# Transformer stack with FFN, HGRN, FoX, convolution and compressed-block sparse attention

A Trainium2 kernel in raw Bass, and a series of changes to it. Each change is traced through the code, then its result is given.

The kernel runs a list of stages over 256 tokens: gated feed-forward stages alternate with mixers, and the `kv` stage prepares keys, values and compressed blocks for `nsa`. The weights of the chunks are loaded on the sync queue and split into high and low parts, the tensor engine multiplies them chunk by chunk into PSUM banks, and the scalar and vector engines read the banks out. Mixer data lives in one `arena` whose column ranges are reused from stage to stage, and small preparation jobs are kept in `tasks` and issued during the first chunk of a feed-forward stage. Order comes from counters: each engine or DMA stream has a semaphore, `mark` returns a point on it, and `wait` holds an engine until that point. Inside the feed-forward loop the waits advance by the mark counts given in `per`.

## The inputs

The reference program's inputs, by name, type and shape:

~~~text
x: float32 [1, 256, 1024]
norm_g: float32 [2, 3, 1024]
ffn_w_in: float32 [2, 2, 1024, 5632]
ffn_w_out: float32 [2, 2, 2816, 1024]
hg_w_in: float32 [1, 1024, 4096]
hg_lb_logits: float32 [1, 1024]
hg_out_norm_g: float32 [1, 128]
hg_w_out: float32 [1, 1024, 1024]
fox_w_in: float32 [1, 1024, 4112]
fox_b_f: float32 [1, 16]
fox_q_norm_g: float32 [1, 64]
fox_k_norm_g: float32 [1, 64]
fox_w_out: float32 [1, 1024, 1024]
ffn1_norm_2: float32 [2, 1024]
ffn1_w_in_2: float32 [2, 1024, 5632]
ffn1_w_out_2: float32 [2, 2816, 1024]
mix_norm_2: float32 [2, 1024]
ffn2_norm_2: float32 [2, 1024]
ffn2_w_in_2: float32 [2, 1024, 5632]
ffn2_w_out_2: float32 [2, 2816, 1024]
conv_w_in_2: float32 [1, 1024, 3072]
conv_w_2: float32 [1, 3, 1024]
conv_w_out_2: float32 [1, 1024, 1024]
attn_w_q_2: float32 [1, 1024, 1072]
attn_q_norm_2: float32 [1, 64]
attn_w_o_2: float32 [1, 1024, 1024]
kv_norm_2: float32 [1024]
w_kv_2: float32 [1024, 1536]
k_norm_2: float32 [3, 64]
cmp_pe_k_2: float32 [32, 64]
cmp_pe_v_2: float32 [32, 64]
cmp_w1_k_2: float32 [2048, 128]
cmp_w2_k_2: float32 [128, 64]
cmp_w1_v_2: float32 [2048, 128]
cmp_w2_v_2: float32 [128, 64]
rel_bias_2: float32 [32, 16]
~~~

## The kernel

This version passes the check below. Parts that the changes do not touch are left out, as marked.

~~~python
from contextlib import ExitStack
import numpy as np
import concourse.bass as bass
import concourse.mybir as mybir
from concourse.alu_op_type import AluOpType as ALU
ACT = mybir.ActivationFunctionType
AX = mybir.AxisListType
F32 = mybir.dt.float32
F32R = mybir.dt.float32r
I32 = mybir.dt.int32
P = 128
D = 1024
KT = D // P
T = 256
NT = T // P
D_FF = 2816
FC = 256
NCH = D_FF // FC
CW = 512
EPS = 1e-6
NEG = -1e30
MIN_GATE = 1e-30
HG_HEADS = 8
FOX_HEADS = NSA_HEADS = 16
DH = 64
GROUPS = 4
CMP_BLOCK, CMP_STRIDE = 32, 16
NC_CMP = (T - CMP_BLOCK) // CMP_STRIDE + 1
NB_CMP = CMP_STRIDE
N_BUCKETS, MAX_EXACT, MAX_DISTANCE = 32, 16, 4096
REL_ROWS = N_BUCKETS + 1
REL_W = 512
ARENA = 14336
G_NORM = 0
G_FFN1, G_MIX, G_FFN2 = 48, 64, 80
G_KV = 96
G_CONV = 104
G_LB = 128
G_FOXQ, G_FOXK, G_NSAQ, G_KN = 136, 137, 138, 139
G_PE = 142
G_ROWS = 174
class Loop:
    def __init__(self, n, per):
        self.n, self.per, self.var = n, per, None
# ... lines 45 to 47 left out
class Counter:
    def __init__(self, prog, name, step=1):
        self.prog, self.step, self.n = prog, step, 0
        self.sem = prog.stack.enter_context(prog.nc.semaphore(name))
        self.name = name
        prog.counters.append(self)
    def mark(self, ins):
        ins.then_inc(self.sem, self.step)
        self.n += 1
        return Point(self, self.n, self.prog.loop)
# ... lines 58 to 61 left out
    def mark(self, ins):
        return self.done.mark(ins)
    def wait(self, *points, fixed=False):
        cur = self.prog.loop
        for p in points:
            if p is None:
                continue
            c, k = p.counter, p.k
            if p.loop is not None and p.loop is not cur:
                k += (p.loop.n - 1) * p.loop.per.get(c.name, 0)
            moves = cur is not None and not fixed and cur.per.get(c.name, 0) > 0
            if not moves and self.met.get(c.name, 0) >= k:
                continue
            before = self.pending.get(c)
            assert before is None or before[0] == moves, c.name
            self.pending[c] = (moves, max(k, before[1] if before else 0))
    def flush(self):
        return self.eng
# ... lines 80 to 90 left out
class Program:
    def __init__(self, nc, stack):
# ... lines 93 to 96 left out
        self.sp = Engine(self, nc.sync, "sp")
        self.pool = Engine(self, nc.gpsimd, "pool")
    def repeat(self, n, per, body):
        et = mybir.EngineType
# ... lines 101 to 110 left out
class Kernel:
    def __init__(self, nc, stack, t):
        self.nc, self.stack, self.t = nc, stack, t
        g = self.g = Program(nc, stack)
        self.pe, self.act, self.dve, self.sp, self.pool = g.pe, g.act, g.dve, g.sp, g.pool
        sb = self.sb
        self.x = sb("x_tok", [P, NT, D])
        self.xt_hi = sb("xt_hi", [P, KT, T], F32R)
        self.xt_lo = sb("xt_lo", [P, KT, T], F32R)
        self.xg = sb("xt_full", [P, 2, CW])
        self.raw = sb("raw_in", [P, 2, KT // 2, CW])
        self.raw_out = sb("raw_out", [P, FC // P, D])
        self.w_hi = sb("w_hi", [P, 2, KT, CW], F32R)
        self.w_lo = sb("w_lo", [P, 2, KT, CW], F32R)
        self.wo_hi = sb("wo_hi", [P, FC // P, D], F32R)
        self.wo_lo = sb("wo_lo", [P, FC // P, D], F32R)
        self.silu = sb("silu", [P, NT, FC])
        self.h = sb("h_tok", [P, NT, FC])
        self.ht_hi = sb("ht_hi", [P, FC // P * NT, P], F32R)
        self.ht_lo = sb("ht_lo", [P, FC // P * NT, P], F32R)
        self.ident = sb("ident", [P, P])
        self.gains = sb("gains", [P, G_ROWS])
        self.rstd = sb("rstd", [P, NT])
        self.diag = sb("diag", [P, NT, P])
        self.sq_junk = sb("sq_junk", [P, CW])
        self.hn = sb("row_sums", [P, NT, 8])
        self.masks = sb("masks", [P, 8, P], I32)
        self.rowmask = sb("rowmask", [P, NT + 8])
        self.og = sb("hg_gain", [P, P])[:]
        self.lbs = sb("lower_bound", [P, 2, KT])
        self.arena = sb("arena", [P, ARENA])
        self.small = sb("small", [P, 2, 5, 16])
        self.bank = [self.ps(f"bank{t}", [P, CW]) for t in range(2)]
        self.acc = [self.ps(f"acc{i}", [P, CW]) for i in range(4)]
        self.tr = [self.ps(f"tr{i}", [P, CW]) for i in range(2)]
        self.landed = [Counter(g, f"landed_{n}", 16) for n in ("a", "b", "out")]
        self.consts_in = Counter(g, "consts_in", 16)
        self.arena_in = Counter(g, "arena_in", 16)
        self.rel_in = Counter(g, "rel_in", 16)
        self.scratch = Counter(g, "scratch", 16)
        self.stored = Counter(g, "stored", 16)
        self.split_hi = [None, None, None]
        self.split_lo = [None, None, None]
        self.used = [None, None]
        self.w_ready = [[None, None], [None, None]]
        self.used_out = None
        self.par = 0
        self.bank_free = [None, None]
        self.acc_free = [None] * 4
        self.tr_free = [None, None]
        self.queue = []
# ... lines 162 to 165 left out
    def sb(self, name, shape, dt=F32):
        return self.stack.enter_context(self.nc.sbuf_tensor(name, shape, dt))
    def ps(self, name, shape):
        return self.stack.enter_context(self.nc.psum_tensor(name, shape, F32))
    def area(self, at, *shape, parts=P):
        n = int(np.prod(shape))
        assert at + n <= ARENA
        v = self.arena[0:parts, at:at + n]
        if len(shape) == 2:
            v = v.rearrange("p (a b) -> p a b", a=shape[0])
        elif len(shape) == 3:
            v = v.rearrange("p (a b c) -> p a b c", a=shape[0], b=shape[1])
        elif len(shape) == 4:
            v = v.rearrange("p (a b c d) -> p a b c d", a=shape[0], b=shape[1], c=shape[2])
        return v
    def a(self, out, src, func, *after, **kw):
        self.act.wait(*after)
        return self.act.mark(self.act.eng.activation(out, src, func, **kw))
    def tt(self, out, x, y, op, *after):
        self.dve.wait(*after)
        return self.dve.mark(self.dve.eng.tensor_tensor(out, x, y, op))
    def ts(self, out, x, s1, s2, op0, op1, *after):
        self.dve.wait(*after)
        if op1 is None:
            return self.dve.mark(self.dve.eng.tensor_scalar(out, x, s1, None, op0))
        return self.dve.mark(self.dve.eng.tensor_scalar(out, x, s1, s2, op0, op1))
# ... lines 192 to 197 left out
    def mm(self, out, lhs, rhs, *after, start=True, stop=True):
        self.pe.wait(*after)
        return self.pe.mark(self.pe.eng.matmul(out, lhs, rhs, start=start, stop=stop))
# ... lines 201 to 214 left out
    def prefetch(self, piece, par, parts, w=CW):
        sl = (slice(None), par, slice(piece * KT // 2, (piece + 1) * KT // 2), slice(0, w))
        self.splits = self.split_piece(piece, self.w_hi[sl], self.w_lo[sl], self.raw[:, piece, :, 0:w], parts,
                                       self.used[par], by_tile=bool(self.fill)) or []
    def prefetch_out(self, src, by_tile=False):
        return self.split_piece(2, self.wo_hi[:], self.wo_lo[:], self.raw_out[:], [(lambda r: r, src)],
                                None if by_tile else self.used_out, by_tile)
    def ffn_src(self, w_in, c):
        v = w_in.rearrange("(k p) (g n) -> p k g n", p=P, g=2)
        if not isinstance(c, int):
            c = self.sp.queue.snap(c)
        return lambda piece: [
            (lambda r, g=g: r[:, :, g * FC:(g + 1) * FC],
             v[:, piece * KT // 2:(piece + 1) * KT // 2, g, bass.ds(c * FC, FC)]) for g in range(2)]
    def mat_src(self, w, c0, wd=CW):
        v = w.rearrange("(k p) n -> p k n", p=P)
        return lambda piece: [(lambda r: r, v[:, piece * KT // 2:(piece + 1) * KT // 2, c0:c0 + wd])]
# ... lines 232 to 304 left out
    def norm(self, t):
        self.squares(t)
        return self.ts(self.diag[:, t, :], self.ident[:], self.rstd[:, t:t + 1], None, ALU.mult, None,
                       self.rms(t), self.diag_free[t])
    def to_xt(self, src, gain=None, normed=False, deferred=False, ready=None):
        pe, act, dve = self.pe, self.act, self.dve
        self.xt_ready = [[], []]
# ... lines 312 to 369 left out
    def take_task(self):
        if self.tasks:
            self.tasks.pop(0)()
    def finish_tasks(self):
        self.fill = None
        while self.tasks:
            self.tasks.pop(0)()
    def x_tile(self, t, k):
        return self.x[:, t, k * P:(k + 1) * P]
    def ffn(self, w_in, w_out, gain, last=False):
# ... lines 380 to 385 left out
        def read(t, point):
            act.wait(point)
            act.wait(rstd_at[t], fixed=True)
            act.wait(self.h_at[t])
            s = act.mark(act.eng.activation(self.silu[:, t, :], self.bank[t][:, 0:FC], ACT.Silu,
                                            scale=self.rstd[:, t:t + 1]))
            dve.wait(s, state["turned"])
            self.h_at[t] = dve.mark(dve.eng.scalar_tensor_tensor(
                self.h[:, t, :], self.bank[t][:, FC:2 * FC], self.rstd[:, t:t + 1], self.silu[:, t, :],
                ALU.mult, ALU.mult))
            self.bank_free[t] = self.h_at[t]
        def turn():
            pe.wait(*self.h_at, self.tr_free[0])
            for f in range(FC // P):
                for t in range(NT):
                    i = f * NT + t
                    ins = pe.eng.transpose(self.tr[0][:, i * P:(i + 1) * P],
                                           self.h[:, t, f * P:(f + 1) * P], self.ident[:])
            state["turned"] = pe.mark(ins)
            full = self.tr[0][:].rearrange("p (i n) -> p i n", n=P)
            act.wait(state["turned"], self.used_out)
            self.ht_hi_at = act.mark(act.eng.activation(self.ht_hi[:], full, ACT.Copy))
            dve.wait(self.ht_hi_at)
            self.ht_at = dve.mark(dve.eng.tensor_tensor(self.ht_lo[:], full, self.ht_hi[:].bitcast(F32),
                                                        ALU.subtract))
            self.tr_free[0] = self.ht_at
        def second(c, start, stop):
            pe.wait(self.ht_at, self.split_lo[2])
            for t in range(NT):
                for half in range(2):
                    a = 2 * t + half
                    if start:
                        pe.wait(self.acc_free[a])
                    cols = slice(half * CW, (half + 1) * CW)
                    for f in range(FC // P):
                        i = f * NT + t
                        mm = pe.eng.matmul
                        mm(self.acc[a][:], self.ht_hi[:, i, :], self.wo_hi[:, f, cols],
                           start=(start and f == 0), stop=False)
                        mm(self.acc[a][:], self.ht_hi[:, i, :], self.wo_lo[:, f, cols], start=False, stop=False)
                        ins = mm(self.acc[a][:], self.ht_lo[:, i, :], self.wo_hi[:, f, cols], start=False,
                                 stop=(stop and f == FC // P - 1))
                    if stop:
                        self.acc_at[a] = pe.mark(ins)
            self.used_out = self.acc_at[3] if stop else pe.mark(ins)
        def body(c, start=False):
            if not isinstance(c, int):
                c = self.sp.queue.snap(c)
            self.prefetch_out(w_out_v[c] if isinstance(c, int) else w_out_v[bass.ds(c, 1)].rearrange(
                "c p k n -> (c p) k n"))
            self.chunk(read, between=turn)
            second(c, start, False)
        self.acc_at = [None] * 4
        self.queue.insert(0, (self.ffn_src(w_in, 1), CW))
        self.h_at = list(self.h_at_prev)
        self.fill = self.take_task if self.tasks else None
        self.chunk(read)
        self.finish_tasks()
        self.queue.insert(0, (self.ffn_src(w_in, 2), CW))
        body(0, start=True)
        per = {"done_act": 2 * 6, "done_dve": 2 * 6, "done_pe": 2 * 4,
               "landed_a": 4, "landed_b": 4, "landed_out": 2}
        def two(i):
            for j in range(2):
                c = i * 2 + (1 + j)
                self.queue.insert(0, (self.ffn_src(w_in, c + 2), CW))
                body(c)
        self.g.repeat((NCH - 3) // 2, per, two)
        self.prefetch_out(w_out_v[NCH - 2])
        self.chunk(read, between=turn)
        split_last = self.prefetch_out(w_out_v[NCH - 1], by_tile=True)
        whole, ready = [self.ht_at, self.split_lo[2]], [None, None]
        for c in (NCH - 2, NCH - 1):
            for f in range(FC // P):
# ... lines 460 to 473 left out
                for t in range(NT):
                    ins = pe.eng.transpose(self.tr[f][:, t * P:(t + 1) * P], self.h[:, t, f * P:(f + 1) * P],
                                           self.ident[:])
                turned = state["turned"] = pe.mark(ins)
                act.wait(read_at)
                split_last[f]()
                full = self.tr[f][:, 0:T].rearrange("p (i n) -> p i n", n=P)
                pair = slice(f * NT, (f + 1) * NT)
                hi_at = self.a(self.ht_hi[:, pair], full, ACT.Copy, turned)
                ready[f] = self.tr_free[f] = self.tt(self.ht_lo[:, pair], full, self.ht_hi[:, pair].bitcast(F32),
                                                     ALU.subtract, hi_at)
# ... lines 485 to 496 left out
            def read(t, point):
                cols = slice(c * CW, (c + 1) * CW)
                self.dve.wait(point, self.src_read, self.sq_at[t])
                self.bank_free[t] = self.dve.mark(self.dve.eng.tensor_tensor(
                    self.x[:, t, cols], self.bank[t][:], self.x[:, t, cols], ALU.add))
                self.x_done(t, c, self.bank_free[t])
# ... lines 503 to 506 left out
    def conv(self):
# ... lines 508 to 511 left out
        u = self.area(4096, KT, T + taps - 1)
        self.pool.wait(*self.x_ready)
        zero = self.pool.mark(self.pool.eng.memset(u[:, :, 0:taps - 1], 0.0))
        c_at, z_at = {}, []
        pair = lambda v, n: v[:, 2 * n:2 * n + 2]
        for i in range(2):
            def read(t, p, i=i):
                self.b_at = self.bank_free[t] = self.a(
                    pair(b, 2 * i + t), self.bank[t][:].rearrange("p (f n) -> p f n", f=2), ACT.Copy, p)
            self.chunk(read, feature_major=True)
        for i in range(2):
            def read(t, p, i=i):
                dst = pair(u, 2 * i + t)[:, :, taps - 1:]
                c_at[2 * i + t] = self.bank_free[t] = self.a(
                    dst, self.bank[t][:].rearrange("p (f n) -> p f n", f=2), ACT.Copy, p)
            self.chunk(read, feature_major=True)
        for i in range(2):
            def read(t, p, i=i):
                n = 2 * i + t
                dst = pair(u, n)[:, :, taps - 1:]
                q = self.bank_free[t] = self.tt(dst, self.bank[t][:].rearrange("p (f n) -> p f n", f=2), dst,
                                                ALU.mult, p, c_at[n], zero)
                for f in range(2):
                    k = 2 * n + f
                    g = lambda j: self.gains[:, G_CONV + j * KT + k:G_CONV + j * KT + k + 1]
                    r = self.ts(y[:, k], u[:, k, 0:T], g(0), None, ALU.mult, None, q)
                    r = self.stt(y[:, k], u[:, k, 1:T + 1], g(1), y[:, k], ALU.mult, ALU.add, r)
                    r = self.stt(y[:, k], u[:, k, 2:T + 2], g(2), y[:, k], ALU.mult, ALU.add, r)
                z_at.append(self.tt(pair(y, n), pair(y, n), pair(b, n), ALU.mult, r, self.b_at))
# ... lines 541 to 548 left out
        self.out_projection()
    def head_rms(self, t, src, heads, width, point, slot=0):
        sq = self.sq_junk[:, 0:heads * width]
        ss, ms, r = (self.small[:, slot, j, 0:heads] for j in range(3))
# ... lines 553 to 559 left out
        return r, self.a(r, ss, ACT.Sqrt, p)
    def turn_heads(self, t, src, dst, gain, *after):
        self.pe.wait(self.tr_free[t], *after)
        for i in range(4):
# ... lines 564 to 588 left out
    def fox(self):
# ... lines 590 to 612 left out
        here = load(bf, bass.AP(tensor=b_f.tensor, offset=b_f.offset, ap=[[0, P], [1, FOX_HEADS]]))
        pool.wait(*self.x_ready)
        pool.wait(pool.mark(pool.eng.memset(ones, 1.0)))
        set_at = pool.mark(pool.eng.memset(nct, 0.0))
        self.to_xt(self.x_tile, gain=G_NORM + 32, normed=True)
# ... lines 618 to 628 left out
            def read(t, p, i=i, dst_t=dst_t, gain=gain):
                c = i % 2
                turn_todo()
                cols = tmp[:, t, c * CW:(c + 1) * CW]
                self.dve.wait(turned.get((i - 2, t)))
                n = self.normed_heads(t, p, cols)
                def later():
                    last[i, t] = self.turn_heads(
                        t, lambda j: tmp[:, t, c * CW + j * P:c * CW + (j + 1) * P],
                        dst_t[:, 4 * c:4 * c + 4, t * P:(t + 1) * P], gain, n)
                    turned[i, t] = self.turned_at
                todo.append(later)
            self.chunk(read)
        def read(t, p):
            turn_todo()
            h = self.small[:, t, 3, :]
            p = self.bank_free[t] = self.tt(z[:, t], self.bank[t][:, 0:FOX_HEADS], bf, ALU.add, p, here)
            q = self.a(h, z[:, t], ACT.Abs, p)
            q = self.a(h, h, ACT.Exp, q, scale=-1.0)
            q = self.a(h, h, ACT.Ln, q, bias=1.0)
            self.lf_at[t] = self.stt(lf[:, t], z[:, t], 0.0, h, ALU.min, ALU.subtract, q)
# ... lines 650 to 652 left out
        def cumulate():
            pe.wait(set_at, here, *self.tr_free)
            o = self.tr[0]
            self.mm(o[:, 0:16], upto, lf[:, 0], *self.lf_at)
# ... lines 657 to 690 left out
        def values(i):
            h, t = steps[i]
            a = 2 * t + h // 8
            pe.wait(st["pt", i], v_at[h // 8], self.acc_free[a])
            for b in range(t + 1):
                p = self.mm(self.acc[a][:, (h % 8) * DH:(h % 8 + 1) * DH], pt[:, i % 2, b * P:(b + 1) * P],
# ... lines 697 to 726 left out
            def read(t, p, i=i):
                v_at[i] = self.bank_free[0] = self.a(v[:, t, i * CW:(i + 1) * CW], self.bank[0][:], ACT.Copy, p)
# ... lines 729 to 734 left out
            def read(t, p, i=i):
                c = g[:, t, i * CW:(i + 1) * CW]
                if i == 0:
                    g_at[t, 0] = self.bank_free[0] = self.a(c, self.bank[0][:], ACT.Copy, p)
                    return
                while todo_steps:
                    todo_steps.pop(0)()
                if t == 0:
                    for tile in range(NT):
                        c0 = g[:, tile, 0:CW]
                        g_at[tile, 0] = self.a(c0, c0, ACT.Sigmoid, g_at[tile, 0])
                g_at[t, 1] = self.bank_free[0] = self.a(c, self.bank[0][:], ACT.Sigmoid, p)
                gate(t, 0)
                gate(t, 1)
# ... lines 749 to 758 left out
    def hgrn(self):
        H = HG_HEADS
# ... lines 761 to 769 left out
        pool, pe, dve = self.pool, self.pe, self.dve
        pool.wait(*self.x_ready)
        pt_zero = pool.mark(pool.eng.memset(pt[:], 0.0))
        self.to_xt(self.x_tile, gain=G_NORM + 8, normed=True)
        k_at, q_at = [], []
        for i in range(2):
            def read(t, p, i=i):
                n = 2 * i + t
                src = self.bank[t][:].rearrange("p (f n) -> p f n", f=2)
                f_ = prods[1][:, 2 * n:2 * n + 2]
                p1 = self.a(f_, src, ACT.Sigmoid, p)
                p2 = self.bank_free[t] = self.a(kk[:, 2 * n:2 * n + 2], src, ACT.Sigmoid, p, scale=-1.0)
                for f in range(2):
                    h = 2 * n + f
                    lb, om = self.lbs[:, 0, h:h + 1], self.lbs[:, 1, h:h + 1]
                    p1 = self.ts(prods[1][:, h], prods[1][:, h], om, lb, ALU.mult, ALU.add, p1, self.lb_at)
                    k_at.append(self.ts(kk[:, h], kk[:, h], om, None, ALU.mult, None, p2))
                prods_at[1] = self.ts(f_, f_, MIN_GATE, None, ALU.max, None, p1)
            self.chunk(read, feature_major=True)
        for i in range(2):
            def read(t, p, i=i):
                n = 2 * i + t
                self.bank_free[t] = self.a(
                    qq[:, 2 * n:2 * n + 2], self.bank[t][:].rearrange("p (f n) -> p f n", f=2), ACT.Silu, p)
                q_at.append(self.bank_free[t])
# ... lines 795 to 798 left out
        def scores_step(level, grp):
# ... lines 800 to 803 left out
            for tile in range(NT if level <= 7 else 1):
                a = 2 * (n % 2) + tile
                acc = self.acc[a]
                pe.wait(*ready[level, grp], self.acc_free[a])
                s0, t0, w = tile * P, tile * P, P
                if level == 7:
# ... lines 810 to 853 left out
        def values(grp, t):
            a = 2 * grp + t
            pe.wait(state["pt"][grp], state["half"], state["cross"][grp], self.v_at, self.acc_free[a])
            for h in range(4):
                hc = slice((4 * grp + h) * P, (4 * grp + h + 1) * P)
# ... lines 859 to 891 left out
            def read(t, p, i=i):
                self.v_at = self.bank_free[t] = self.a(v[:, t, i * CW:(i + 1) * CW], self.bank[t][:], ACT.Copy, p)
# ... lines 894 to 896 left out
            def read(t, p, i=i):
                c = g[:, t, i * CW:(i + 1) * CW].rearrange("p (h d) -> p h d", h=4)
                self.bank_free[t] = self.a(c, self.bank[t][:].rearrange("p (h d) -> p h d", h=4), ACT.Silu, p)
                g_at[i, t] = self.tt(c, c, self.og.unsqueeze(1).to_broadcast([P, 4, P]), ALU.mult,
                                     self.bank_free[t])
                if i == 1:
                    while todo:
                        todo.pop(0)()
                    if t == 0:
                        gate(0, 0)
                        gate(0, 1)
                    gate(1, t)
# ... lines 909 to 916 left out
    KV_T, KV_V, KV_CT, KV_CV, KV_CB = 0, 2048, 3072, 3136, 4160
# ... lines 918 to 920 left out
    def kv_areas(self):
        class Areas:
            pass
        a = Areas()
        a.kt = self.area(self.KV_T, 2, GROUPS, T)
        a.vv = self.area(self.KV_V, 2, NT, GROUPS * DH)
        a.kct = self.area(self.KV_CT, GROUPS, NB_CMP)
        a.vcb = self.area(self.KV_CV, 2, CW)
        a.cb = self.area(self.KV_CB, NT, NSA_HEADS, NB_CMP)
        a.w1 = self.area(4672, CMP_BLOCK, P)
        a.kv0 = self.area(8768, GROUPS, T)
        a.blk = [self.area(9792, GROUPS, T), self.area(10816, GROUPS, T)]
        a.dup = self.area(11840, 2, GROUPS, 2, DH)
        a.w2 = self.area(12864, 2, DH)
        a.hid = self.area(12992, 2, GROUPS * NC_CMP + 4)
        a.kc = self.area(13120, GROUPS, 2, DH)
        a.vc = self.area(13632, GROUPS, DH)
        a.relb = self.area(13888, NSA_HEADS)
        return a
    def kv_prepare(self):
        t_, a = self.t, self.kv_areas()
        pe, act, pool = self.pe, self.act, self.pool
        kct, vcb, cb, w1, w2, relb = a.kct, a.vcb, a.cb, a.w1, a.w2, a.relb
        act.wait(*self.x_ready)
        load = lambda d, s_: self.arena_in.mark(act.eng.dma_start(d, s_))
        load_rel = lambda d, s_: self.rel_in.mark(act.eng.dma_start(d, s_))
        load_rel(relb[0:N_BUCKETS], t_["rel_bias_2"])
        oh = self.area(9792, 2, REL_W)
        here = load_rel(oh[0:REL_ROWS], t_["c_rel"].rearrange("a r w -> r a w"))
        load(w1[0:DH], t_["cmp_w1_k_2"].rearrange("(j d) h -> d j h", d=DH))
        load(w1[DH:P], t_["cmp_w1_v_2"].rearrange("(j d) h -> d j h", d=DH))
        load(w2[:, 0], t_["cmp_w2_k_2"])
        self.w_cmp_at = load(w2[:, 1], t_["cmp_w2_v_2"])
        pool.wait(*self.x_ready)
        pool.wait(pool.mark(pool.eng.memset(relb[N_BUCKETS:REL_ROWS], NEG)))
        set_at = pool.mark(pool.eng.memset(kct, 0.0))
        self.kv_here, self.kv_set = here, set_at
        rb = relb[0:REL_ROWS]
        rows = self.area(8768, REL_W)
        n = NSA_HEADS * REL_W
        scr = self.bias_rows = self.nc.dram_tensor("bias_rows", (P, NSA_HEADS, REL_W), F32, kind="Internal").ap()
        def by_distance():
            p = self.mm(self.acc[0][0:NSA_HEADS, :], rb, oh[0:REL_ROWS, 1], here, set_at, self.acc_free[0])
            p = self.acc_free[0] = self.a(rows[0:NSA_HEADS], self.acc[0][0:NSA_HEADS, :], ACT.Copy, p)
            act.wait(p)
            r_ap = rows[0:NSA_HEADS].unsqueeze(1).to_broadcast([NSA_HEADS, P, REL_W])
            self.bias_wrote = self.scratch.mark(act.eng.dma_start(scr.rearrange("c h w -> h c w"), r_ap))
        def by_block(t, half):
            pe.wait(here, set_at, self.acc_free[1])
            for b in range(8 * half, 8 * half + 8):
                first = T + t * P - CMP_STRIDE * b - (CMP_BLOCK - 1) if b < NC_CMP else 0
                o = self.acc[1][:].rearrange("p (t h n) -> p t n h", t=NT, h=NSA_HEADS)[:, t, b]
                self.bias_done = self.mm(o, oh[0:REL_ROWS, 0, first:first + P], rb)
        def keep():
            self.acc_free[1] = self.cb_at = self.a(
                cb, self.acc[1][:].rearrange("p (t h n) -> p t h n", t=NT, h=NSA_HEADS), ACT.Copy, self.bias_done)
        return [lambda: None] * 8 + [by_distance] + [lambda t=t, half=half: by_block(t, half) for t in range(NT) for half in range(2)] + [keep]
    def kv(self):
        a = self.kv_areas()
        kt, vv, kct, vcb, w1, kv0, blk, dup = a.kt, a.vv, a.kct, a.vcb, a.w1, a.kv0, a.blk, a.dup
        w2, hid, kc, vc = a.w2, a.hid, a.kc, a.vc
        pe, act, dve, pool = self.pe, self.act, self.dve, self.pool
        here, set_at, wrote, bias_done = self.kv_here, self.kv_set, self.bias_wrote, self.bias_done
        self.to_xt(self.x_tile, gain=G_KV, normed=True)
        def read0(t, p):
            self.kv0_at = self.bank_free[t] = self.a(
                kv0[:, 2 * t:2 * t + 2], self.bank[t][:].rearrange("p (f n) -> p f n", f=2), ACT.Copy, p, wrote)
        self.chunk(read0, feature_major=True)
        blk_at = []
        for j in range(2):
            pe_col = self.gains[:, G_PE + 16 * j:G_PE + 16 * j + 16].unsqueeze(1).to_broadcast(
                [P, GROUPS * T // 16, 16])
            blk_at.append(self.tt(blk[j].rearrange("p g (n j) -> p (g n) j", j=16),
                                  kv0.rearrange("p g (n j) -> p (g n) j", j=16), pe_col, ALU.add,
                                  self.kv0_at, bias_done))
        todo = []
        def branch(br):
            def read(t, p):
                while todo:
                    todo.pop(0)()
                self.dve.wait(self.dup_free[t], bias_done)
                self.v_pts.append(self.a(vv[:, br, t], self.bank[t][:, GROUPS * DH:CW], ACT.Copy, p))
                n = self.normed_heads(t, p, dup[:, t], dup=2, width=GROUPS * DH)
                def later():
                    self.k_pts.append(self.turn_heads(
                        t, lambda j: dup[:, t, j].rearrange("p a d -> p (a d)"),
                        kt[:, br, :, t * P:(t + 1) * P], G_KN + 1 + br, n))
                    self.dup_free[t] = self.turned_at
                todo.append(later)
            return read
        self.dup_free, self.v_pts, self.k_pts = [None, None], [], []
        for br in range(2):
            self.chunk(branch(br))
        def hidden(kv, q):
            rows_ = slice(kv * DH, (kv + 1) * DH)
            o = self.acc[2 + kv][:, 0:GROUPS * NC_CMP]
            pe.wait(*blk_at, self.w_cmp_at, self.acc_free[2 + kv])
            for j in range(8 * q, 8 * q + 8):
                b = blk[j // 16].rearrange("p g (n j) -> p g n j", j=16)
                n0 = j // 16
                p = self.mm(o.rearrange("p (g n) -> p g n", g=GROUPS), w1[rows_, j],
                            b[rows_, :, n0:n0 + NC_CMP, j % 16], start=(j == 0), stop=(j == CMP_BLOCK - 1))
            at["hidden", kv] = p
        def gelu():
            for kv in range(2):
                at["hid", kv] = self.acc_free[2 + kv] = self.a(
                    hid[:, kv, 0:GROUPS * NC_CMP], self.acc[2 + kv][:, 0:GROUPS * NC_CMP], ACT.Gelu_apprx_tanh,
                    at["hidden", kv])
            tb = self.area(4672, NSA_HEADS, T)
            scr = self.bias_rows
            act.wait(at["hid", 1], wrote)
            src = bass.AP(tensor=scr.tensor, offset=scr.offset + P - 1,
                          ap=[[NSA_HEADS * REL_W - 1, P], [REL_W, NSA_HEADS], [1, T]])
            self.tb_at = self.scratch.mark(act.eng.dma_start(tb, src))
        n = NC_CMP
        out = self.acc[0]
        rows8 = self.area(13904, 8, NB_CMP)[0:n]
        def outputs():
            pe.wait(at["hid", 0], at["hid", 1], self.acc_free[0])
            for kv in range(2):
                for g in range(GROUPS):
                    i = kv * GROUPS + g
                    p = self.mm(out[0:NC_CMP, i * DH:(i + 1) * DH], hid[:, kv, g * NC_CMP:(g + 1) * NC_CMP],
                                w2[:, kv])
            ss, ms, r = (self.small[0:n, 0, j, 0:GROUPS] for j in range(3))
            k3 = out[0:n, 0:GROUPS * DH].rearrange("p (g d) -> p g d", g=GROUPS)
            sq = self.sq_junk[0:n, 0:GROUPS * DH].rearrange("p (g d) -> p g d", g=GROUPS)
            vc_at = self.a(vc[0:n], out[0:n, GROUPS * DH:CW].rearrange("p (g d) -> p g d", g=GROUPS), ACT.Copy, p)
            q = self.a(sq, k3, ACT.Square, p, self.sq_free, self.sq_junk_at)
            q = self.red(ss, sq, ALU.add, q, self.rms_free[0])
            self.sq_free = q
            q = self.ts(ms, ss, 1.0 / DH, EPS, ALU.mult, ALU.add, q)
            dve.wait(q)
            q = dve.mark(dve.eng.reciprocal(ss, ms))
            q = self.a(r, ss, ACT.Sqrt, q)
            for j in range(2):
                q = self.tt(kc[0:n, :, j], k3, r.unsqueeze(2).to_broadcast([n, GROUPS, DH]), ALU.mult, q, p)
            self.rms_free[0] = self.acc_free[0] = at["kc"] = q
            at["vc"] = self.a(rows8, self.ident[0:n, 0:NB_CMP].unsqueeze(1).to_broadcast([n, 8, NB_CMP]), ACT.Copy, vc_at)
        def spread():
            o = self.acc[1][:, 0:GROUPS * DH]
            p = self.mm(o, rows8.rearrange("p h n -> p (h n)"), vc[0:n].rearrange("p g d -> p (g d)"), at["vc"],
                        self.acc_free[1])
            mask = self.rowmask[:, NT:NT + 8].rearrange("p (g h) -> p g h", g=2).unsqueeze(3).to_broadcast(
                [P, 2, 4, DH])
            for half in range(2):
                v4 = o.rearrange("p (g d) -> p g d", g=GROUPS)[:, 2 * half:2 * half + 2].unsqueeze(2).to_broadcast(
                    [P, 2, 4, DH])
                self.vcb_at = self.tt(vcb[:, half].rearrange("p (g h d) -> p g h d", g=2, h=4), v4, mask, ALU.mult, p)
            self.acc_free[1] = self.vcb_at
        def turn_keys():
            pe.wait(at["kc"], self.tr_free[0])
            for g in range(GROUPS):
                ins = pe.eng.transpose(self.tr[0][:, g * NB_CMP:g * NB_CMP + n],
                                       kc[0:n, g].rearrange("p a d -> p (a d)"), self.ident[0:n, 0:n])
            p = pe.mark(ins)
            self.tr_free[0] = self.kct_at = self.a(
                kct[:, :, 0:n], self.tr[0][:, 0:GROUPS * NB_CMP].rearrange("p (g n) -> p g n", g=GROUPS)[:, :, 0:n],
                ACT.Copy, p, set_at, scale=self.gains[:, G_KN:G_KN + 1])
        nothing = lambda: None
        at = {}
        self.tasks = todo + [lambda kv=kv, q=q: hidden(kv, q) for kv in range(2) for q in range(4)] + [
            nothing, gelu, nothing, nothing, outputs, nothing, spread, nothing, turn_keys]
    def nsa_chunks(self):
        w = self.t["attn_w_q_2"][0]
        return ([(self.mat_src(w, 0), CW), (self.mat_src(w, D, 3 * NSA_HEADS), 3 * NSA_HEADS), (self.mat_src(w, CW), CW)]
                + [(self.mat_src(self.t["attn_w_o_2"][0], c * CW), CW) for c in range(D // CW)])
    def nsa(self):
        H = NSA_HEADS
        assert T // 64 <= 16 and T <= 512
        kt = self.area(self.KV_T, 2, GROUPS, T)
        vv = self.area(self.KV_V, 2, NT, GROUPS * DH)
        kct = self.area(self.KV_CT, GROUPS, NB_CMP)
        vcb = self.area(self.KV_CV, 2, CW)
        cb = self.area(self.KV_CB, NT, H, NB_CMP)
        tb = self.area(4672, H, T)
        qt = self.area(8768, KT, T)
        tmp = self.area(10816, NT, D)
        s_buf = self.area(12864, 2, 2, T)
        gates = self.area(13888, NT, H, 3)
        nm, den = self.area(13984, NT, 2, H), self.area(14048, NT, 2, H)
        coef = self.area(14112, NT, 2, H)
        cpt = self.area(14176, P)
        pt = self.xg
        pe, act, dve = self.pe, self.act, self.dve
        self.to_xt(self.x_tile, gain=G_MIX + 8, normed=True)
        g_at = self.ts(self.gains[:, G_NSAQ:G_NSAQ + 1], self.gains[:, G_NSAQ:G_NSAQ + 1], DH ** -0.5, None,
                       ALU.mult, None)
        act.wait(g_at)
        later, q_pts, turned_q = [], [[], []], {}
        def q_chunk(i, b=None):
            def read(t, p):
                while later:
                    later.pop(0)()
                n = self.normed_heads(t, p, tmp[:, t, i * CW:(i + 1) * CW], b=b)
                def turn_q():
                    q_pts[i].append(self.turn_heads(
                        t, lambda j: tmp[:, t, i * CW + j * P:i * CW + (j + 1) * P],
                        qt[:, 4 * i:4 * i + 4, t * P:(t + 1) * P], G_NSAQ, n))
                    turned_q[t, i] = self.turned_at
                later.append(turn_q)
            self.chunk(read, b=b)
        def read(t, p):
            while later:
                later.pop(0)()
            self.gates_at = self.bank_free[t] = self.a(
                gates[:, t].rearrange("p h b -> p (h b)"), self.bank[t][:, 0:3 * H], ACT.Sigmoid, p)
# ... lines 1128 to 1132 left out
        def cmp_views(t):
            return (inner[:, t, 0:8 * NB_CMP].rearrange("p (h n) -> p h n", h=8),
                    inner[:, t, P:P + 8], inner[:, t, P + 8:P + 16])
        def cmp_scores(t, half):
            sc = cmp_views(t)[0]
            for odd in range(2):
                pe.wait(self.acc_free[odd], *q_pts[half], self.kct_at)
                rows = slice(DH * odd, DH * odd + DH)
                for i in range(4):
                    h = 8 * half + 2 * i + odd
                    p = self.mm(self.acc[odd][:, i * NB_CMP:(i + 1) * NB_CMP], qt[rows, h // 2, t * P:(t + 1) * P],
                                kct[rows, h * GROUPS // H])
                v4 = lambda a: a.rearrange("p (i o) n -> p i o n", o=2)[:, :, odd]
                self.acc_free[odd] = cmp_at[t] = self.tt(
                    v4(sc), self.acc[odd][:, 0:4 * NB_CMP].rearrange("p (i n) -> p i n", i=4),
                    v4(cb[:, t, 8 * half:8 * half + 8]), ALU.add, p, self.cmp_free)
        def cmp_softmax(t, half):
            sc, mx, sm = cmp_views(t)
# ... lines 1151 to 1165 left out
        def cmp_values(t, half):
            pe.wait(self.vcb_at, self.acc_free[0])
            self.cmp_pv = p = self.mm(self.acc[0][:], cpt, vcb[:, half], cmp_at[t])
            self.acc_free[0] = o_at[t, half] = self.a(
# ... lines 1170 to 1203 left out
        def values(i):
            h, t = steps[i]
            n, g, q4 = (t + 1) * P, h * GROUPS // H, i // 4
            a = q4 % 2 + 2
            pe.wait(st["pt", i], self.acc_free[a], *self.v_pts)
            for br in range(2):
                for b in range(t + 1):
# ... lines 1211 to 1257 left out
    def begin(self, stages):
# ... lines 1259 to 1267 left out
        put = self.consts_in
        def load(dst, src):
            return put.mark(act.eng.dma_start(dst, src))
        load(self.ident[:], t["c_ident"])
# ... lines 1272 to 1299 left out
        pe.wait(last)
        pe.eng.transpose(self.tr[0][:, 0:P], rows[:, 0, :], self.ident[:])
        p = pe.mark(pe.eng.transpose(self.tr[0][:, P:G_ROWS], rows[0:G_ROWS - P, 1, :],
                                     self.ident[0:G_ROWS - P, 0:G_ROWS - P]))
        act.wait(p)
        self.gains_at = act.mark(act.eng.activation(self.gains[:], self.tr[0][:, 0:G_ROWS], ACT.Copy))
        dve.wait(self.gains_at)
        pe.wait(self.gains_at)
# ... lines 1308 to 1328 left out
        return self.MIXER_CHUNKS[kind](self)
    MIXER_CHUNKS = {"conv": conv_chunks, "hgrn": hgrn_chunks, "fox": fox_chunks, "kv": kv_chunks,
                    "nsa": nsa_chunks}
    MIXERS = {"conv": conv, "hgrn": hgrn, "fox": fox, "kv": kv, "nsa": nsa}
    def run(self, stages):
        self.queue = [c for s in stages for c in self.chunks_of(s)]
        self.begin(stages)
        for s, following in zip(stages, stages[1:] + [None]):
            if s[0] == "ffn":
                if following == ("kv",):
                    self.tasks = self.kv_prepare()
                self.ffn(*s[1:])
            else:
                self.MIXERS[s[0]](self)
        assert not self.queue, len(self.queue)
        self.end()
def rel_tables():
    n = np.arange(T)
    nf = np.maximum(n, 1).astype(np.float32)
    large = MAX_EXACT + (np.log(nf / np.float32(MAX_EXACT)) / np.float32(np.log(MAX_DISTANCE / MAX_EXACT))
                         * np.float32(N_BUCKETS - MAX_EXACT)).astype(np.int32)
    bucket = np.where(n < MAX_EXACT, n, np.minimum(large, N_BUCKETS - 1))
    tables = np.zeros((2, REL_ROWS, REL_W), np.float32)
    for which, rel in enumerate((np.arange(REL_W) - T, T - 1 - np.arange(REL_W))):
        row = np.where(rel < 0, N_BUCKETS, bucket[np.clip(rel, 0, T - 1)])
        tables[which, row, np.arange(REL_W)] = 1.0
    return tables
def constants():
    i = np.arange(P)
    s, t = i[:, None], i[None, :]
    masks = [s == t]
    m = 1
    while m < P:
        masks.append((s // (2 * m) == t // (2 * m)) & (s % (2 * m) < m) & (t % (2 * m) >= m))
        m *= 2
    causal = np.zeros((P, 2, P), np.float32)
    causal[:, 1] = np.where(t > s, NEG, 0.0)
    select = np.zeros((P, FOX_HEADS, P), np.float32)
    select[np.arange(FOX_HEADS), np.arange(FOX_HEADS)] = 1.0
    rowmask = np.ones((P, NT + 8), np.float32)
    rowmask[:CMP_BLOCK - 1, 0] = 0.0
    rowmask[:, NT:] = i[:, None] // NB_CMP == np.arange(8)
    return {
        "c_ident": np.eye(P, dtype=np.float32),
        "c_masks": np.stack(masks, 1).astype(np.int32),
        "c_upto": (s <= t).astype(np.float32),
        "c_causal": causal,
        "c_select": select,
        "c_rel": rel_tables(),
        "c_rowmask": rowmask,
    }
def build(nc, t, stages=None):
    with ExitStack() as stack:
        k = Kernel(nc, stack, t)
# ... lines 1383 to 1385 left out
def all_stages(t):
    f_in, f_out = t["ffn_w_in"], t["ffn_w_out"]
    i1, o1, i2, o2 = t["ffn1_w_in_2"], t["ffn1_w_out_2"], t["ffn2_w_in_2"], t["ffn2_w_out_2"]
    return [
# ... lines 1390 to 1397 left out
        ("ffn", i2[0], o2[0], G_FFN2),
        ("kv",),
        ("ffn", i1[1], o1[1], G_FFN1 + 8),
        ("nsa",),
        ("ffn", i2[1], o2[1], G_FFN2 + 8),
    ]
NAMES = [
# ... lines 1405 to 1407 left out
    "conv_w_2", "conv_w_out_2", "attn_w_q_2", "attn_q_norm_2", "attn_w_o_2", "kv_norm_2", "w_kv_2",
    "k_norm_2", "cmp_pe_k_2", "cmp_pe_v_2", "cmp_w1_k_2", "cmp_w2_k_2", "cmp_w1_v_2", "cmp_w2_v_2",
    "rel_bias_2",
]
def kernel(**inputs):
# ... lines 1413 to 1417 left out
    t = {name: nc.dram_tensor(name, a.shape, mybir.dt.from_np(a.dtype), kind="ExternalInput").ap()
         for name, a in arrays.items()}
    t["out"] = nc.dram_tensor("out", (1, T, D), F32, kind="ExternalOutput").ap()
# ... lines 1421 to 1424 left out
~~~

## The check

Each version is built for the chip and then run in the instruction-level simulator with its race detector on. The run must end, and the outputs must be finite and agree with the reference within bounds. A version can fail by a data race (a PSUM bank conflict among them), a semaphore race, a deadlock, NaN or inf, wrong values, a read of memory that it has not written, or a refusal by the build. The simulator fills memory that was never written with NaN and refuses most reads of bytes that still belong to an earlier tile.

## Change 1, to the kernel above

~~~diff
--- before.py
+++ after.py
@@ -135,7 +135,7 @@
         self.sq_junk = sb("sq_junk", [P, CW])
         self.hn = sb("row_sums", [P, NT, 8])
         self.masks = sb("masks", [P, 8, P], I32)
-        self.rowmask = sb("rowmask", [P, NT + 8])
+        self.rowmask = sb("rowmask", [P, NT])
         self.og = sb("hg_gain", [P, P])[:]
         self.lbs = sb("lower_bound", [P, 2, KT])
         self.arena = sb("arena", [P, ARENA])
@@ -146,7 +146,6 @@
         self.landed = [Counter(g, f"landed_{n}", 16) for n in ("a", "b", "out")]
         self.consts_in = Counter(g, "consts_in", 16)
         self.arena_in = Counter(g, "arena_in", 16)
-        self.rel_in = Counter(g, "rel_in", 16)
         self.scratch = Counter(g, "scratch", 16)
         self.stored = Counter(g, "stored", 16)
         self.split_hi = [None, None, None]
@@ -943,16 +942,16 @@
         kct, vcb, cb, w1, w2, relb = a.kct, a.vcb, a.cb, a.w1, a.w2, a.relb
         act.wait(*self.x_ready)
         load = lambda d, s_: self.arena_in.mark(act.eng.dma_start(d, s_))
-        load_rel = lambda d, s_: self.rel_in.mark(act.eng.dma_start(d, s_))
-        load_rel(relb[0:N_BUCKETS], t_["rel_bias_2"])
-        oh = self.area(9792, 2, REL_W)
-        here = load_rel(oh[0:REL_ROWS], t_["c_rel"].rearrange("a r w -> r a w"))
         load(w1[0:DH], t_["cmp_w1_k_2"].rearrange("(j d) h -> d j h", d=DH))
         load(w1[DH:P], t_["cmp_w1_v_2"].rearrange("(j d) h -> d j h", d=DH))
         load(w2[:, 0], t_["cmp_w2_k_2"])
-        self.w_cmp_at = load(w2[:, 1], t_["cmp_w2_v_2"])
+        load(w2[:, 1], t_["cmp_w2_v_2"])
+        load(relb[0:N_BUCKETS], t_["rel_bias_2"])
+        oh = self.area(9792, 2, REL_W)
+        here = load(oh[0:REL_ROWS], t_["c_rel"].rearrange("a r w -> r a w"))
         pool.wait(*self.x_ready)
         pool.wait(pool.mark(pool.eng.memset(relb[N_BUCKETS:REL_ROWS], NEG)))
+        pool.wait(pool.mark(pool.eng.memset(vcb, 0.0)))
         set_at = pool.mark(pool.eng.memset(kct, 0.0))
         self.kv_here, self.kv_set = here, set_at
         rb = relb[0:REL_ROWS]
@@ -974,7 +973,7 @@
         def keep():
             self.acc_free[1] = self.cb_at = self.a(
                 cb, self.acc[1][:].rearrange("p (t h n) -> p t h n", t=NT, h=NSA_HEADS), ACT.Copy, self.bias_done)
-        return [lambda: None] * 8 + [by_distance] + [lambda t=t, half=half: by_block(t, half) for t in range(NT) for half in range(2)] + [keep]
+        return [by_distance] + [lambda t=t, half=half: by_block(t, half) for t in range(NT) for half in range(2)] + [keep]
     def kv(self):
         a = self.kv_areas()
         kt, vv, kct, vcb, w1, kv0, blk, dup = a.kt, a.vv, a.kct, a.vcb, a.w1, a.kv0, a.blk, a.dup
@@ -1014,7 +1013,7 @@
         def hidden(kv, q):
             rows_ = slice(kv * DH, (kv + 1) * DH)
             o = self.acc[2 + kv][:, 0:GROUPS * NC_CMP]
-            pe.wait(*blk_at, self.w_cmp_at, self.acc_free[2 + kv])
+            pe.wait(*blk_at, here, self.acc_free[2 + kv])
             for j in range(8 * q, 8 * q + 8):
                 b = blk[j // 16].rearrange("p g (n j) -> p g n j", j=16)
                 n0 = j // 16
@@ -1056,18 +1055,11 @@
             for j in range(2):
                 q = self.tt(kc[0:n, :, j], k3, r.unsqueeze(2).to_broadcast([n, GROUPS, DH]), ALU.mult, q, p)
             self.rms_free[0] = self.acc_free[0] = at["kc"] = q
-            at["vc"] = self.a(rows8, self.ident[0:n, 0:NB_CMP].unsqueeze(1).to_broadcast([n, 8, NB_CMP]), ACT.Copy, vc_at)
-        def spread():
-            o = self.acc[1][:, 0:GROUPS * DH]
-            p = self.mm(o, rows8.rearrange("p h n -> p (h n)"), vc[0:n].rearrange("p g d -> p (g d)"), at["vc"],
-                        self.acc_free[1])
-            mask = self.rowmask[:, NT:NT + 8].rearrange("p (g h) -> p g h", g=2).unsqueeze(3).to_broadcast(
-                [P, 2, 4, DH])
-            for half in range(2):
-                v4 = o.rearrange("p (g d) -> p g d", g=GROUPS)[:, 2 * half:2 * half + 2].unsqueeze(2).to_broadcast(
-                    [P, 2, 4, DH])
-                self.vcb_at = self.tt(vcb[:, half].rearrange("p (g h d) -> p g h d", g=2, h=4), v4, mask, ALU.mult, p)
-            self.acc_free[1] = self.vcb_at
+            act.wait(vc_at, set_at)
+            for h in range(NSA_HEADS):
+                row, col = (h % 8) * NB_CMP, (h % 8) * DH
+                self.vcb_at = self.arena_in.mark(act.eng.dma_start(
+                    vcb[row:row + n, h // 8, col:col + DH], vc[0:n, h * GROUPS // NSA_HEADS]))
         def turn_keys():
             pe.wait(at["kc"], self.tr_free[0])
             for g in range(GROUPS):
@@ -1080,7 +1072,7 @@
         nothing = lambda: None
         at = {}
         self.tasks = todo + [lambda kv=kv, q=q: hidden(kv, q) for kv in range(2) for q in range(4)] + [
-            nothing, gelu, nothing, nothing, outputs, nothing, spread, nothing, turn_keys]
+            nothing, gelu, nothing, nothing, outputs, nothing, nothing, nothing, nothing, turn_keys]
     def nsa_chunks(self):
         w = self.t["attn_w_q_2"][0]
         return ([(self.mat_src(w, 0), CW), (self.mat_src(w, D, 3 * NSA_HEADS), 3 * NSA_HEADS), (self.mat_src(w, CW), CW)]
@@ -1107,6 +1099,8 @@
         g_at = self.ts(self.gains[:, G_NSAQ:G_NSAQ + 1], self.gains[:, G_NSAQ:G_NSAQ + 1], DH ** -0.5, None,
                        ALU.mult, None)
         act.wait(g_at)
+        dve.wait(self.vcb_at)
+        act.wait(self.vcb_at)
         later, q_pts, turned_q = [], [[], []], {}
         def q_chunk(i, b=None):
             def read(t, p):
@@ -1365,9 +1359,8 @@
     causal[:, 1] = np.where(t > s, NEG, 0.0)
     select = np.zeros((P, FOX_HEADS, P), np.float32)
     select[np.arange(FOX_HEADS), np.arange(FOX_HEADS)] = 1.0
-    rowmask = np.ones((P, NT + 8), np.float32)
+    rowmask = np.ones((P, NT), np.float32)
     rowmask[:CMP_BLOCK - 1, 0] = 0.0
-    rowmask[:, NT:] = i[:, None] // NB_CMP == np.arange(8)
     return {
         "c_ident": np.eye(P, dtype=np.float32),
         "c_masks": np.stack(masks, 1).astype(np.int32),
~~~

The matmul and masked multiplies that filled `vcb` become sixteen DMAs from `vc` over a zeroed buffer, all preparation loads share `arena_in` with `here` marked last, and `by_distance` is queued without the empty tasks. Two things are to be checked: whether every element of `vcb` outside the copied blocks is zero before the copies land, and whether `vc` stays intact until all sixteen copies have read it.

`set_at` marks the memset of `kct`, and ahead of it stands `pool.wait(pool.mark(pool.eng.memset(vcb, 0.0)))`. The `kct` memset therefore starts only when all of `vcb`, arena columns 3136 to 4160, is zero. `act.wait(vc_at, set_at)` precedes the sixteen `dma_start` calls. Each copies 15 rows by 64 columns to rows from (h % 8) * 16 and columns from (h % 8) * 64 of half h // 8. The zeros are down before the first copy, and what lies outside the blocks keeps them.

`vc` spans columns 13632 to 13888, and `s_buf` in `nsa` takes 12864 to 13888. At the head of `nsa`, `dve.wait(self.vcb_at)` and `act.wait(self.vcb_at)` hold the vector and scalar engines. `vcb_at` is the sum of all marks through the sixteenth copy, so it needs every increment of each, and `vc` is read out by then.

`here` is likewise the sum of six loads. The copies wait for `vc_at`, which follows matmuls queued behind `hidden`, so no copy can fill that count early.

Verdict: it passes the check.

Result: the version passed the check.

## Change 2, on top of change 1

~~~diff
--- before.py
+++ after.py
@@ -942,13 +942,13 @@
         kct, vcb, cb, w1, w2, relb = a.kct, a.vcb, a.cb, a.w1, a.w2, a.relb
         act.wait(*self.x_ready)
         load = lambda d, s_: self.arena_in.mark(act.eng.dma_start(d, s_))
+        load(relb[0:N_BUCKETS], t_["rel_bias_2"])
+        oh = self.area(9792, 2, REL_W)
+        here = load(oh[0:REL_ROWS], t_["c_rel"].rearrange("a r w -> r a w"))
         load(w1[0:DH], t_["cmp_w1_k_2"].rearrange("(j d) h -> d j h", d=DH))
         load(w1[DH:P], t_["cmp_w1_v_2"].rearrange("(j d) h -> d j h", d=DH))
         load(w2[:, 0], t_["cmp_w2_k_2"])
-        load(w2[:, 1], t_["cmp_w2_v_2"])
-        load(relb[0:N_BUCKETS], t_["rel_bias_2"])
-        oh = self.area(9792, 2, REL_W)
-        here = load(oh[0:REL_ROWS], t_["c_rel"].rearrange("a r w -> r a w"))
+        self.w_cmp_at = load(w2[:, 1], t_["cmp_w2_v_2"])
         pool.wait(*self.x_ready)
         pool.wait(pool.mark(pool.eng.memset(relb[N_BUCKETS:REL_ROWS], NEG)))
         pool.wait(pool.mark(pool.eng.memset(vcb, 0.0)))
@@ -973,7 +973,7 @@
         def keep():
             self.acc_free[1] = self.cb_at = self.a(
                 cb, self.acc[1][:].rearrange("p (t h n) -> p t h n", t=NT, h=NSA_HEADS), ACT.Copy, self.bias_done)
-        return [by_distance] + [lambda t=t, half=half: by_block(t, half) for t in range(NT) for half in range(2)] + [keep]
+        return [lambda: None] * 8 + [by_distance] + [lambda t=t, half=half: by_block(t, half) for t in range(NT) for half in range(2)] + [keep]
     def kv(self):
         a = self.kv_areas()
         kt, vv, kct, vcb, w1, kv0, blk, dup = a.kt, a.vv, a.kct, a.vcb, a.w1, a.kv0, a.blk, a.dup
@@ -1013,7 +1013,7 @@
         def hidden(kv, q):
             rows_ = slice(kv * DH, (kv + 1) * DH)
             o = self.acc[2 + kv][:, 0:GROUPS * NC_CMP]
-            pe.wait(*blk_at, here, self.acc_free[2 + kv])
+            pe.wait(*blk_at, self.w_cmp_at, self.acc_free[2 + kv])
             for j in range(8 * q, 8 * q + 8):
                 b = blk[j // 16].rearrange("p g (n j) -> p g n j", j=16)
                 n0 = j // 16
@@ -1033,7 +1033,6 @@
             self.tb_at = self.scratch.mark(act.eng.dma_start(tb, src))
         n = NC_CMP
         out = self.acc[0]
-        rows8 = self.area(13904, 8, NB_CMP)[0:n]
         def outputs():
             pe.wait(at["hid", 0], at["hid", 1], self.acc_free[0])
             for kv in range(2):
~~~

The `relb` and `oh` loads move ahead of the `w1` and `w2` loads on `arena_in`, `hidden` waits for `w_cmp_at`, eight empty tasks precede `by_distance`, and the unused `rows8` goes. Two things are to be checked: whether `w1` and `w2` have landed when `hidden` passes `w_cmp_at`, and whether `arena_in` reaching the count of `here` means `relb` and `oh` have landed.

`w_cmp_at` is the last of six loads on `arena_in`, 96 above the count at entry. The next DMAs on that semaphore are the sixteen copies in `outputs`, and `act.wait(vc_at, set_at)` holds them behind matmuls that are queued after `hidden`. When `hidden` waits, 96 can only be the full sum of the six loads, so `w1` and `w2` have landed there.

`here` is now the second mark, 32 above entry. The four `w1` and `w2` loads are issued right behind it with no wait between, and they add up to 64 more to the same semaphore. The Trainium skill, "DMA: Bandwidth & Descriptors", states that a DMA's 16 is made of increments from engines that finish independently, and that early increments of a later DMA can fill the count of an earlier one.

With one engine's share of `oh` outstanding, a single increment from a `w1` or `w2` load brings the sum to 32. The tensor engine's wait for `here` in `by_distance` can pass on it, with part of `relb` or `oh` missing. That is a semaphore race on `arena_in`.

Verdict: it fails with a semaphore race.

Result: the version failed with a semaphore race.

~~~text
SemaphoreRace: PE (I-8589) waits for semaphore $109 arena_in >= 96, which can be met by Activation (I-8456) (incremented it to 80), Activation (I-8457) (incremented it to 96) and also by Activation (I-8460) (incremented it to 144), Activation (I-8461) (incremented it to 160): on hardware the wait may pass after either.
~~~

## Change 3, on top of change 1

~~~diff
--- before.py
+++ after.py
@@ -146,6 +146,7 @@
         self.landed = [Counter(g, f"landed_{n}", 16) for n in ("a", "b", "out")]
         self.consts_in = Counter(g, "consts_in", 16)
         self.arena_in = Counter(g, "arena_in", 16)
+        self.rel_in = Counter(g, "rel_in", 16)
         self.scratch = Counter(g, "scratch", 16)
         self.stored = Counter(g, "stored", 16)
         self.split_hi = [None, None, None]
@@ -942,13 +943,14 @@
         kct, vcb, cb, w1, w2, relb = a.kct, a.vcb, a.cb, a.w1, a.w2, a.relb
         act.wait(*self.x_ready)
         load = lambda d, s_: self.arena_in.mark(act.eng.dma_start(d, s_))
+        load_rel = lambda d, s_: self.rel_in.mark(act.eng.dma_start(d, s_))
+        load_rel(relb[0:N_BUCKETS], t_["rel_bias_2"])
+        oh = self.area(9792, 2, REL_W)
+        here = load_rel(oh[0:REL_ROWS], t_["c_rel"].rearrange("a r w -> r a w"))
         load(w1[0:DH], t_["cmp_w1_k_2"].rearrange("(j d) h -> d j h", d=DH))
         load(w1[DH:P], t_["cmp_w1_v_2"].rearrange("(j d) h -> d j h", d=DH))
         load(w2[:, 0], t_["cmp_w2_k_2"])
-        load(w2[:, 1], t_["cmp_w2_v_2"])
-        load(relb[0:N_BUCKETS], t_["rel_bias_2"])
-        oh = self.area(9792, 2, REL_W)
-        here = load(oh[0:REL_ROWS], t_["c_rel"].rearrange("a r w -> r a w"))
+        self.w_cmp_at = load(w2[:, 1], t_["cmp_w2_v_2"])
         pool.wait(*self.x_ready)
         pool.wait(pool.mark(pool.eng.memset(relb[N_BUCKETS:REL_ROWS], NEG)))
         pool.wait(pool.mark(pool.eng.memset(vcb, 0.0)))
@@ -973,7 +975,7 @@
         def keep():
             self.acc_free[1] = self.cb_at = self.a(
                 cb, self.acc[1][:].rearrange("p (t h n) -> p t h n", t=NT, h=NSA_HEADS), ACT.Copy, self.bias_done)
-        return [by_distance] + [lambda t=t, half=half: by_block(t, half) for t in range(NT) for half in range(2)] + [keep]
+        return [lambda: None] * 8 + [by_distance] + [lambda t=t, half=half: by_block(t, half) for t in range(NT) for half in range(2)] + [keep]
     def kv(self):
         a = self.kv_areas()
         kt, vv, kct, vcb, w1, kv0, blk, dup = a.kt, a.vv, a.kct, a.vcb, a.w1, a.kv0, a.blk, a.dup
@@ -1033,7 +1035,6 @@
             self.tb_at = self.scratch.mark(act.eng.dma_start(tb, src))
         n = NC_CMP
         out = self.acc[0]
-        rows8 = self.area(13904, 8, NB_CMP)[0:n]
         def outputs():
             pe.wait(at["hid", 0], at["hid", 1], self.acc_free[0])
             for kv in range(2):
~~~

The `relb` and `oh` loads go first and count on a new `rel_in`, the `w1` and `w2` loads stay on `arena_in`, eight empty tasks precede `by_distance`, and `rows8` is removed. Two things are to be checked: whether `here` on `rel_in` means that `relb` and `oh` have both landed, and whether the waits in `hidden` order its matmuls after the `w1` loads.

`load_rel` is called twice, for `relb[0:N_BUCKETS]` and `oh[0:REL_ROWS]`, and `here` is the second mark, 32 on `rel_in`. The `w1` and `w2` loads and the sixteen copies count on `arena_in`. Only the two table loads can supply the 32, so `here` means that both have landed whole.

`hidden` waits for `blk_at`, which waits for `kv0_at`, and the activations in `read0` wait for `wrote`, the store of `bias_rows`. `by_distance` issues that store on the scalar engine's queue, behind the `w1` and `w2` loads. Both its sides have 16 (`NSA_HEADS`) as slowest dimension, so it runs on all 16 DMA engines. The Trainium skill, "DMA: Bandwidth & Descriptors", states that an engine's semaphore increment lands only after every earlier write from that engine.

The full count of `wrote` thus covers the `w1` and `w2` writes on every engine, and `hidden` comes after them although `w_cmp_at` is not waited for. The empty tasks issue nothing, and `rows8` was a view without a user.

Verdict: it passes the check.

Result: the version passed the check.

## Change 4, to the kernel above

~~~diff
--- before.py
+++ after.py
@@ -974,7 +974,7 @@
         def keep():
             self.acc_free[1] = self.cb_at = self.a(
                 cb, self.acc[1][:].rearrange("p (t h n) -> p t h n", t=NT, h=NSA_HEADS), ACT.Copy, self.bias_done)
-        return [lambda: None] * 8 + [by_distance] + [lambda t=t, half=half: by_block(t, half) for t in range(NT) for half in range(2)] + [keep]
+        return [by_distance] + [lambda t=t, half=half: by_block(t, half) for t in range(NT) for half in range(2)] + [keep]
     def kv(self):
         a = self.kv_areas()
         kt, vv, kct, vcb, w1, kv0, blk, dup = a.kt, a.vv, a.kct, a.vcb, a.w1, a.kv0, a.blk, a.dup
@@ -1014,7 +1014,7 @@
         def hidden(kv, q):
             rows_ = slice(kv * DH, (kv + 1) * DH)
             o = self.acc[2 + kv][:, 0:GROUPS * NC_CMP]
-            pe.wait(*blk_at, self.w_cmp_at, self.acc_free[2 + kv])
+            pe.wait(*blk_at, here, self.acc_free[2 + kv])
             for j in range(8 * q, 8 * q + 8):
                 b = blk[j // 16].rearrange("p g (n j) -> p g n j", j=16)
                 n0 = j // 16
~~~

The eight empty tasks ahead of `by_distance` are removed, and `hidden` waits for `here` in place of `w_cmp_at`. Two things are to be checked: whether `by_distance` and `by_block`, now taken earlier, still read `relb` and `oh` only after they have landed, and whether the waits left in `hidden` order its matmuls after the `w1` loads.

`kv_prepare` issues all its loads before it returns the task list, so taking `by_distance` first moves no load. `by_distance` passes `here, set_at` to its matmul, and `by_block` has `pe.wait(here, set_at, self.acc_free[1])`. `here` is the second of two marks on `rel_in`, 32, supplied by the `relb` and `oh` loads alone. `set_at` follows the waited memset of the last `relb` row. Both tables are complete however early the tasks run. The scratch `rows`, columns 8768 to 9280, lies between `w1`, which ends at 8768, and `oh`, which starts at 9792.

`hidden` keeps its wait for `blk_at`. Those additions wait for `kv0_at`, and `read0` waits for `wrote`, the `bias_rows` store that `by_distance` puts on the scalar queue after the `w1` and `w2` loads. The store's slowest dimension is 16 on both sides, so all 16 DMA engines carry it. Each engine's increment is a strongly ordered write, landing after every earlier write of that engine. A complete `wrote` therefore has the `w1` and `w2` data landed, and `hidden` starts after it.

Verdict: it passes the check.

Result: the version passed the check.

## Change 5, to the kernel above

~~~diff
--- before.py
+++ after.py
@@ -943,10 +943,9 @@
         kct, vcb, cb, w1, w2, relb = a.kct, a.vcb, a.cb, a.w1, a.w2, a.relb
         act.wait(*self.x_ready)
         load = lambda d, s_: self.arena_in.mark(act.eng.dma_start(d, s_))
-        load_rel = lambda d, s_: self.rel_in.mark(act.eng.dma_start(d, s_))
-        load_rel(relb[0:N_BUCKETS], t_["rel_bias_2"])
+        load(relb[0:N_BUCKETS], t_["rel_bias_2"])
         oh = self.area(9792, 2, REL_W)
-        here = load_rel(oh[0:REL_ROWS], t_["c_rel"].rearrange("a r w -> r a w"))
+        here = load(oh[0:REL_ROWS], t_["c_rel"].rearrange("a r w -> r a w"))
         load(w1[0:DH], t_["cmp_w1_k_2"].rearrange("(j d) h -> d j h", d=DH))
         load(w1[DH:P], t_["cmp_w1_v_2"].rearrange("(j d) h -> d j h", d=DH))
         load(w2[:, 0], t_["cmp_w2_k_2"])
~~~

The loads of `relb` and `oh` count on `arena_in` in place of `rel_in`, ahead of the four `w1` and `w2` loads that already count there. Two things are to be checked: whether `arena_in` reaching the count of `here` means that `relb` and `oh` have landed, and whether the count of `w_cmp_at` still covers every `w1` and `w2` load.

`here` is now the second mark that `kv_prepare` makes on `arena_in`, 32 above the count at entry. The two `w1` loads and two `w2` loads follow on the scalar queue with no wait between, and they count on the same semaphore, up to 64 more. A DMA's 16 is not one event: its engines post their increments separately, each when its own share has landed, and nothing orders one engine against another.

Suppose one engine still writes its rows of `oh`. The semaphore stands at 31 above entry, and an engine that has finished its share of a `w1` or `w2` load makes it 32. `by_distance` and `by_block` have the tensor engine wait for exactly this count before they read `rb` and `oh`. The wait can be met by either set of loads, so it does not prove that the tables have landed. That is a semaphore race on `arena_in`.

`w_cmp_at` is the sixth mark, 96 above entry and the sum of all six loads. `hidden` waits for it and finds `w1` and `w2` complete, but the earlier wait for `here` is already broken.

Verdict: it fails with a semaphore race.

Result: the version failed with a semaphore race.

~~~text
SemaphoreRace: PE (I-8587) waits for semaphore $109 arena_in >= 96, which can be met by Activation (I-8456) (incremented it to 80), Activation (I-8457) (incremented it to 96) and also by Activation (I-8460) (incremented it to 144), Activation (I-8461) (incremented it to 160): on hardware the wait may pass after either.
~~~

## Change 6, on top of change 3

~~~diff
--- before.py
+++ after.py
@@ -953,7 +953,6 @@
         self.w_cmp_at = load(w2[:, 1], t_["cmp_w2_v_2"])
         pool.wait(*self.x_ready)
         pool.wait(pool.mark(pool.eng.memset(relb[N_BUCKETS:REL_ROWS], NEG)))
-        pool.wait(pool.mark(pool.eng.memset(vcb, 0.0)))
         set_at = pool.mark(pool.eng.memset(kct, 0.0))
         self.kv_here, self.kv_set = here, set_at
         rb = relb[0:REL_ROWS]
@@ -1015,7 +1014,7 @@
         def hidden(kv, q):
             rows_ = slice(kv * DH, (kv + 1) * DH)
             o = self.acc[2 + kv][:, 0:GROUPS * NC_CMP]
-            pe.wait(*blk_at, here, self.acc_free[2 + kv])
+            pe.wait(*blk_at, self.w_cmp_at, self.acc_free[2 + kv])
             for j in range(8 * q, 8 * q + 8):
                 b = blk[j // 16].rearrange("p g (n j) -> p g n j", j=16)
                 n0 = j // 16
~~~

The memset of `vcb` is removed from `kv_prepare`, and `hidden` waits for `w_cmp_at` in place of `here`. Two things are to be checked: whether `w1` has landed when `hidden` passes its waits, and whether every element of `vcb` that `cmp_values` reads holds a value this stage gave it, zeros outside the copied blocks included.

`w_cmp_at` is the fourth of four loads on `arena_in`, and the copies that count there later wait for `vc_at`, behind matmuls queued after `hidden`. The wait in `hidden` therefore needs all increments of the four loads, and `w1` has landed.

`cmp_values` multiplies all 128 rows of `cpt`, eight heads of 16 blocks, with the 512 columns of `vcb[:, half]`. For head h the copies fill only 15 rows and 64 columns on the diagonal. In each head's 64 columns the rows of the seven other heads must be zero, or their probabilities enter the sum. The removed memset was what zeroed them.

`vcb` is columns 3136 to 4160 of an arena that all mixers share. `conv`, which the stage list can only hold ahead of `kv`, keeps `u` from column 4096 on and writes its projections there. Columns 4096 to 4160 are the last 64 of half 1, those of head 15, so such leftovers of an earlier mixer are weighted by the probabilities of heads 8 to 14 and added to its output. The compressed branch of `nsa` comes out wrong.

Verdict: it gives wrong values.

Result: the version gave wrong values.

~~~text
output 0 (1, 256, 1024): relative error 5.440e-02 (under 2e-2 is asked for); farthest at (0, 133, 93): -10.373046875 for -20.665056228637695
~~~
